# A change to a kernel

A Trainium2 kernel in raw Bass. Each change is traced through the code before it is run; then its result is given, and at the end why.

## The inputs

From the reference program:

~~~python
D_MODEL = 1024
BATCH = 1
SEQ = 1024
DEPTH = 2
N_MIXERS = 3
EPS = 1e-6
D_FF = 4 * D_MODEL
MLSTM_HEADS = 4
MLSTM_DV = D_MODEL // MLSTM_HEADS
MLSTM_DQK = MLSTM_DV // 2
MLSTM_CHUNK = 128
GATE_SOFTCAP = 15.0
MLSTM_QK = MLSTM_HEADS * MLSTM_DQK
MLSTM_IN = 2 * MLSTM_QK + 2 * D_MODEL + 2 * MLSTM_HEADS
DIFF_HEADS = 8
DIFF_DH = D_MODEL // (2 * DIFF_HEADS)
DIFF_DV = 2 * DIFF_DH
Q_BLOCK = 128
ROPE_THETA = 10000.0
SSD_INNER = 2 * D_MODEL
SSD_HEADDIM = 64
SSD_HEADS = SSD_INNER // SSD_HEADDIM
SSD_GROUPS = 8
SSD_STATE = 128
SSD_CONV = 4
SSD_CHUNK = 128
SSD_BC = SSD_GROUPS * SSD_STATE
SSD_CONV_DIM = SSD_INNER + 2 * SSD_BC
SSD_IN = SSD_INNER + SSD_CONV_DIM + SSD_HEADS
kernel_name = 'hybrid_mlstm_diffattn_ssd_trunk'
~~~

The reference program's inputs, by name, type and shape:

~~~text
x: float32 [1, 1024, 1024]
ln_mix: float32 [2, 1024]
ln_mlp: float32 [2, 1024]
w_up: float32 [2, 1024, 4096]
w_down: float32 [2, 4096, 1024]
ln_f: float32 [1024]
mlstm_w_in: float32 [1, 1024, 3080]
mlstm_b_gate: float32 [1, 8]
mlstm_norm: float32 [1, 1024]
mlstm_w_out: float32 [1, 1024, 1024]
diff_w_in: float32 [1, 1024, 3072]
diff_lam: float32 [1, 4, 64]
diff_norm: float32 [1, 128]
diff_w_out: float32 [1, 1024, 1024]
ssd_w_in: float32 [0, 1024, 6176]
ssd_conv_w: float32 [0, 4, 4096]
ssd_conv_b: float32 [0, 4096]
ssd_dt_bias: float32 [0, 32]
ssd_A_log: float32 [0, 32]
ssd_D: float32 [0, 32]
ssd_norm: float32 [0, 2048]
ssd_w_out: float32 [0, 2048, 1024]
~~~

## The kernel

This version passes the check below. Parts that the changes do not touch are left out, as marked.

~~~python
import math
import concourse.bass as bass
from concourse import mybir
from contextlib import ExitStack
import numpy as np
D = 1024
S = 1024
P = 128
NT = D // P
HALF = S // 2
NB = S // P
DFF = 4 * D
MH = 4
MV = D // MH
MQ = MV // 2
AH = 8
EPS = 1e-6
CAP = 15.0
NEG = -1e30
BATCHES = [-(-(m + 1) // 3) for m in range(NB)]
BEFORE = [sum(BATCHES[:m]) for m in range(NB)]
BATCH = sum(BATCHES)
RSQRT_LINKS = 9
FEED_AT = [(7, 0, 0), (3, 3, 3), (2, 2, 2), (1, 2, 2), (1, 2, 2), (0, 1, 1), (0, 1, 1), (0, 1, 1),
           (1, 3, 6)]
SWAP_AT = [2, 5]
MAP = [slice(0, 64), slice(64, 128)]
LAM_INIT = 0.8 - 0.6 * math.exp(-0.3 * 1)
def rope_constants():
    dh = D // (2 * AH)
    inv = (np.float32(10000.0) ** (-np.arange(0, dh, 2, dtype=np.float32) / np.float32(dh))).astype(np.float32)
    ang = np.arange(S, dtype=np.float32)[None, :] * inv[:, None]
    c, s = np.cos(ang), np.sin(ang)
    return (np.concatenate([c, c, c, c], 0).astype(np.float32),
            np.concatenate([-s, s, -s, s], 0).astype(np.float32))
class Chain:
    def __init__(self, engine, sem):
        self.engine, self.sem, self.base, self.n = engine, sem, 0, 0
    def link(self, ins):
        ins.then_inc(self.sem, 1)
        self.n += 1
        self.engine.wait_ge(self.sem, self.base + self.n)
    def turn(self, start, index, per):
        self.base, self.n = start + index * per, 0
    def straight(self, start):
        self.base, self.n = start, 0
class Feed:
    def __init__(self, do, total):
        self.do, self.total, self.at = do, total, 0
    def __call__(self, n):
        end = min(self.at + n, self.total)
        self.do(self.at, end)
        self.at = end
def trunk(nc, x, ln_mix, ln_mlp, w_up, w_down, ln_f, m_w_in, m_b, m_norm, m_w_out,
          a_w_in, a_lam, a_norm, a_w_out, cos_t, sin_t, out):
    f32, f32r, i32 = mybir.dt.float32, mybir.dt.float32r, mybir.dt.int32
    ALU, ACT, AX = mybir.AluOpType, mybir.ActivationFunctionType, mybir.AxisListType
    ds = bass.ds
    G_GATE = 0
    G_MIX = [1, 1 + 24 + 8 + 64]
    G_OUT = [g + 24 for g in G_MIX]
    G_MLP = [g + 8 for g in G_OUT]
    LATE = [MV // P, 1]
    EARLY = [NT - n for n in LATE]
    HID_OUT = [0, 2 * LATE[0] + 64]
    HID_MLP = [n + 2 * late for n, late in zip(HID_OUT, LATE)]
    hspill = nc.dram_tensor("hspill", [P, NT, S], f32, kind="Internal").ap()
    with ExitStack() as ctx:
        def sem(name):
            return ctx.enter_context(nc.semaphore(name))
        def sb(name, shape, dt=f32, stack=ctx):
            return stack.enter_context(nc.sbuf_tensor(name, shape, dt))
# ... lines 73 to 92 left out
        w_lo = sb("w_lo", [P, 2, NT, P], f32r)
        with ExitStack() as s:
            fin = sb("fin", [P, NT, S], stack=s)
            fout = sb("fout", [P, NT, D], stack=s)
        with ExitStack() as s:
            a_next = sb("a_next", [P, 3, S], stack=s)
            swap = sb("swap", [P, 2, S], stack=s)
            q_hi = sb("q_hi", [P, 2, S], f32r, stack=s)
# ... lines 101 to 106 left out
        one = (sb("one_hi", [P, NT, S], f32r), sb("one_lo", [P, NT, S], f32r))
        with ExitStack() as s:
            x_tok = sb("x_tok", [P, NB, D], stack=s)
        with ExitStack() as s:
            m_next = sb("m_next", [P, 4, S], stack=s)
            m_cur = sb("m_cur", [P, 4, S], stack=s)
# ... lines 113 to 117 left out
            cb = sb("cb", [P, 8, P], stack=s)
        two = (sb("two_hi", [P, NT, S], f32r), sb("two_lo", [P, NT, S], f32r))
        MIX_IN = [one, two]
        MLP_IN, MLP_HID = [two, one], [one, two]
        NORM_TO = [one, two, two, one]
        def flat(t):
            return t.rearrange("p a b -> p (a b)")
# ... lines 125 to 136 left out
        ROW = [0, 2, 1, 3, 4]
# ... lines 138 to 141 left out
        dps = ctx.enter_context(nc.psum_tensor("dps", [P, 2, HALF], f32))
        aps = ctx.enter_context(nc.psum_tensor("aps", [P, 4, HALF], f32))
        mps = ctx.enter_context(nc.psum_tensor("mps", [P, 2, HALF], f32))
# ... lines 145 to 152 left out
        half_done = sem("half_done")
        evac = sem("evac")
# ... lines 155 to 175 left out
        pool_rot, rot_ready, qk_hi, qk_ready = sem("pool_rot"), sem("rot_ready"), sem("qk_hi"), sem("qk_ready")
        q_lo_ready, q_repeated = sem("q_lo_ready"), sem("q_repeated")
        vt_done, vt_ready = sem("vt_done"), sem("vt_ready")
        s_done, max_ready, exp_done = sem("s_done"), sem("max_ready"), sem("exp_done")
# ... lines 180 to 186 left out
        def _(sp):
            def load_panel(g, slot, src):
                if g is not None:
                    sp.wait_ge(w_split, g - 2)
                sp.dma_start(w_raw[:, slot], src).then_inc(w_ld[slot], 16)
            def tiles(w, col):
                return w[:, ds(col, P)].rearrange("(t p) n -> p t n", p=P)
            x_v = x[0].rearrange("(n p) d -> p n d", p=P)
            def load_x(start, end):
                for d in range(start, end):
                    sp.dma_start(x_tok[:, :, d * P:(d + 1) * P],
                                 x_v[:, :, d * P:(d + 1) * P]).then_inc(x_ld[d], 16)
# ... lines 199 to 211 left out
            def mixer_loads(layer):
                def six(i, first=False):
                    g = G_MIX[layer] + 6 * i
                    for p in range(6):
                        if layer == 0:
# ... lines 217 to 222 left out
                        else:
                            w = a_w
                            col = (p % 3) * D + (2 * i + p // 3) * P
                        slot = (G_MIX[layer] + p) % 2
                        if first and layer == 0 and p < 2:
                            if p == 1:
                                load_x(3, NT)
                                sp.wait_ge(gate_split, 1)
                            load_panel(None, slot, tiles(w, col))
                        else:
                            load_panel(g + p, slot, tiles(w, col))
                        if first and p == 1:
                            sp.wait_ge(act_ready, 32 * layer + 16)
# ... lines 236 to 253 left out
            def mlp_loads(layer):
                g0 = G_MLP[layer]
                with sp.Fori(0, 4) as c:
                    with sp.Fori(0, 4) as i:
                        for p in range(2):
                            load_panel(g0 + 16 * c + 2 * i + p, (g0 + p) % 2,
                                       tiles(w_up[layer], c * D + i * (2 * P) + p * P))
                    with sp.Fori(0, 4) as i:
                        for p in range(2):
                            src = w_down[layer][ds(c * D, D), ds(i * (2 * P) + p * P, P)]
                            load_panel(g0 + 16 * c + 8 + 2 * i + p, (g0 + p) % 2,
                                       src.rearrange("(t p) n -> p t n", p=P))
# ... lines 266 to 275 left out
        def _(pool):
# ... lines 277 to 288 left out
            nc.gpsimd.affine_select(out=mask_qk[:, :], in_=mask_qk[:, :], compare_op=ALU.is_ge,
                                    fill=NEG, base=0, pattern=[[-1, P]],
                                    channel_multiplier=1).then_inc(const_ok, 1)
            def split(g, slot, use, first=False):
                pool.wait_ge(w_ld[slot], 16 * use)
                if not first:
                    pool.wait_ge(half_done, 2 * (g - 1))
                nc.gpsimd.tensor_tensor(w_hi[:, slot], w_raw[:, slot],
                                        ones[:, :].unsqueeze(1).broadcast_to([P, NT, P]),
                                        ALU.mult).then_inc(pool_chain, 1)
                pool.wait_ge(pool_chain, 4 + g)
                nc.gpsimd.tensor_tensor(w_lo[:, slot], w_raw[:, slot], w_hi[:, slot].bitcast(f32),
                                        ALU.subtract).then_inc(w_split, 1)
# ... lines 302 to 307 left out
            split(2, 0, 1)
            def pairs(start, end):
                with pool.Fori(0, (end - start) // 2) as i:
                    split(start + 2 * i, 1, i + (start + 1) // 2)
                    split(start + 1 + 2 * i, 0, i + (start + 1) // 2)
# ... lines 313 to 326 left out
            def rotate(hd, j):
                x, partner = a_next[:, j], swap[:, j]
                pool.wait_ge(swapped[j], 64 * hd + 64)
                nc.gpsimd.tensor_tensor(partner, partner, sinb[:, :], ALU.mult).then_inc(pool_rot, 1)
                nc.gpsimd.tensor_tensor(x, x, cosb[:, :], ALU.mult).then_inc(pool_rot, 1)
                pool.wait_ge(pool_rot, 4 * hd + 2 * j + 2)
                nc.gpsimd.tensor_tensor(x, x, partner, ALU.add).then_inc(rot_ready, 1)
            def attention_head(i, a, more=True):
                g = 3 * (a + 1) + G_MIX[1]
                for p in range(3):
                    if p < 2:
                        rotate(2 * i + a, p)
                    if more:
                        split(g + p + 6 * i, (g + p) % 2, (g + p + 1) // 2 + 3 * i)
# ... lines 341 to 358 left out
        def _(pe):
            def half_panel(g, slot, half, hi, lo, ready=None, base=0, hook=None):
                if half == 0:
                    pe.wait_ge(w_split, g)
                pe.wait_ge(evac, 2 * g + half - 1)
                for k in range(NT):
                    if ready is not None:
                        pe.wait_ge(ready, base + 2 * k + half + 1)
                    rh, rl = hi[:, k, half * HALF:(half + 1) * HALF], lo[:, k, half * HALF:(half + 1) * HALF]
                    nc.tensor.matmul(dps[:, half], w_hi[:, slot, k], rh, start=(k == 0), stop=False)
                    nc.tensor.matmul(dps[:, half], w_lo[:, slot, k], rh, start=False, stop=False)
                    last = nc.tensor.matmul(dps[:, half], w_hi[:, slot, k], rl, start=False,
                                            stop=(k == NT - 1))
                    if hook and k == 3:
                        hook()
                last.then_inc(half_done, 1)
            def dense(x_in, g0, slot0, start, end):
                for u in range(start, end):
                    p, half, k = u // 16, (u // 8) % 2, u % 8
                    g, slot = g0 + p, (slot0 + p) % 2
                    if k == 0:
                        if half == 0:
                            pe.wait_ge(w_split, g)
                        pe.wait_ge(evac, 2 * g + half - 1)
                    rh, rl = (t[:, k, half * HALF:(half + 1) * HALF] for t in x_in)
                    nc.tensor.matmul(dps[:, half], w_hi[:, slot, k], rh, start=(k == 0), stop=False)
                    nc.tensor.matmul(dps[:, half], w_lo[:, slot, k], rh, start=False, stop=False)
                    last = nc.tensor.matmul(dps[:, half], w_hi[:, slot, k], rl, start=False, stop=(k == NT - 1))
                    if k == NT - 1:
                        last.then_inc(half_done, 1)
            def sum_squares(e):
                pe.wait_ge(act_ready, 16 * (e + 1))
                if e == 0:
                    pe.wait_ge(x_added, 2 * (NT - 1))
                for j in range(NB):
                    last = nc.tensor.matmul(mps[:, 0, j:j + 1], acc[:, j // 4, (j % 4) * P:(j % 4 + 1) * P],
                                            ones[:, 0:1], start=True, stop=True)
                last.then_inc(ss_done, 1)
            def broadcast_rstd(e):
                pe.wait_ge(rstd_ready, e + 1)
                for j in range(NB):
                    last = nc.tensor.matmul(aps[:, j // 4, (j % 4) * P:(j % 4 + 1) * P],
                                            rstd[:, j:j + 1].broadcast_to([P, P]), ident[:, :],
                                            start=True, stop=True)
                last.then_inc(bc_done, 1)
            def first_panel(g, e):
                half_panel(g, g % 2, 0, *NORM_TO[e], act_ready, 16 * e)
                sum_squares(e)
                half_panel(g, g % 2, 1, *NORM_TO[e], act_ready, 16 * e,
                           hook=lambda: broadcast_rstd(e))
            def panels(g, slot0, n, hi, lo, ready=None, base=0, skip=0):
                for p in range(skip, n):
                    for half in range(2):
                        half_panel(g + p, (slot0 + p) % 2, half, hi, lo,
                                   ready if p == 0 else None, base)
            def mlp(layer):
                g0, e = G_MLP[layer], 2 * layer + 1
                s0 = g0 % 2
                A, H = MLP_IN[layer], MLP_HID[layer]
                first_panel(g0, e)
                panels(g0, s0, 2, *A, skip=1)
                with pe.Fori(1, 4) as i:
                    panels(g0 + 2 * i, s0, 2, *A)
                def down(c):
                    g = g0 + 16 * c + 8
                    panels(g, s0, 2, *H, ready=hid_ready, base=HID_MLP[layer] + 16 * c)
                    with pe.Fori(1, 4) as i:
                        panels(g + 2 * i, s0, 2, *H)
                with pe.Fori(0, 3) as c:
                    down(c)
                    with pe.Fori(0, 4) as i:
                        panels(g0 + 16 * (c + 1) + 2 * i, s0, 2, *A)
                down(3)
            def out_tile(layer, half, k):
                g, slot, (hi, lo) = G_OUT[layer], G_OUT[layer] % 2, MIX_IN[layer]
                rh, rl = hi[:, k, half * HALF:(half + 1) * HALF], lo[:, k, half * HALF:(half + 1) * HALF]
                nc.tensor.matmul(dps[:, half], w_hi[:, slot, k], rh, start=(k == 0), stop=False)
                nc.tensor.matmul(dps[:, half], w_lo[:, slot, k], rh, start=False, stop=False)
                return nc.tensor.matmul(dps[:, half], w_hi[:, slot, k], rl, start=False, stop=(k == NT - 1))
            def early_tile(layer, k):
                if 0 <= k < EARLY[layer]:
                    if k == 0:
                        pe.wait_ge(w_split, G_OUT[layer])
                        pe.wait_ge(evac, 2 * G_OUT[layer])
                    pe.wait_ge(y_early, EARLY[0] * layer + k + 1)
                    for half in range(2):
                        out_tile(layer, half, k)
            def out_product(layer):
                g = G_OUT[layer]
                for half in range(2):
                    for k in range(EARLY[layer], NT):
                        pe.wait_ge(hid_ready, HID_OUT[layer] + LATE[layer] * half + k - EARLY[layer] + 1)
                        last = out_tile(layer, half, k)
                    last.then_inc(half_done, 1)
                panels(g, g % 2, 2, *MIX_IN[layer], skip=1)
                with pe.Fori(1, 4) as i:
                    panels(g + 2 * i, g % 2, 2, *MIX_IN[layer])
            pe.wait_ge(const_ok, 4)
            for s in range(NT + 2):
# ... lines 458 to 484 left out
            sum_squares(0)
            half_panel(G_MIX[0], G_MIX[0] % 2, 0, *one, hook=lambda: broadcast_rstd(0))
            half_panel(G_MIX[0], G_MIX[0] % 2, 1, *one)
            def gate_transposes():
                pe.wait_ge(gate_act, 2)
                for c in range(NB):
                    last = nc.tensor.transpose(aps[:, c // 4, (c % 4) * P:(c % 4 + 1) * P],
                                               g_out[:, c * P:(c + 1) * P], ident[:, :])
                last.then_inc(gt_done, 1)
            def mlstm_core(hd, feed, early=lambda s: None):
                feed(8)
                pe.wait_ge(rowsel_ready, 2 * hd + 1)
                for half in range(2):
                    last = nc.tensor.matmul(aps[:, half], ones[:, :], rowsel[:, half], start=True, stop=True)
                last.then_inc(rb_done, 1)
                pe.wait_ge(rowsel_ready, 2 * hd + 2)
                for half in range(2):
                    last = nc.tensor.matmul(aps[:, 2 + half], ones[:, :], selrow[:, half * HALF:(half + 1) * HALF],
                                            start=True, stop=True)
                last.then_inc(rb_done, 1)
                feed(4)
                pe.wait_ge(nm_ready, hd + 1)
                for s in range(NB + 1):
                    if s < NB:
# ... lines 509 to 516 left out
                        nc.tensor.matmul(aps[:, b, 3 * P:4 * P], mk_cur[:, tok], mq_cur[:, tok],
                                         start=True, stop=True).then_inc(a_done, 1)
                        feed(3)
                    if s >= 1:
# ... lines 521 to 523 left out
                        pe.wait_ge(st_ready, 9 * hd + c + 1)
                        if c >= 2:
                            pe.wait_ge(num_out, n - 1)
                        nc.tensor.matmul(aps[:, 2 + b, 0:MV + 1], pm[:, b], vt[:, b], start=True, stop=False)
                        nc.tensor.matmul(aps[:, 2 + b, 0:MV + 1], qs[:, b], st[:, b], start=False, stop=True)
                        nc.tensor.matmul(mps[:, 0, 0:MV + 1], kw[:, b], vt[:, b],
                                         start=True, stop=True).then_inc(n_done, 1)
                        feed(2 if s < NB else 20)
                        early(s)
                pe.wait_ge(hy_ready, hd + 1)
                for j in range(2):
                    for c in range(NB):
                        last = nc.tensor.transpose(aps[:, 2 * j + c // 4, (c % 4) * P:(c % 4 + 1) * P],
                                                   hn[:, c, j * P:(j + 1) * P], ident[:, :])
                last.then_inc(hy_done, 1)
            panels(G_MIX[0], G_MIX[0] % 2, 6, *one, skip=1)
            gate_transposes()
            with pe.Fori(0, MH - 1) as hd:
                feed = Feed(lambda u, v: dense(one, G_MIX[0] + 6 * (hd + 1), G_MIX[0] % 2, u, v), 6 * 16)
                mlstm_core(hd, feed)
                feed(6 * 16)
            mlstm_core(MH - 1, lambda n: None, lambda s: early_tile(0, s - (NB + 1 - EARLY[0])))
            out_product(0)
            mlp(0)
            def scores(hd, m, first=False):
                n = 8 * hd + m
                w = max(P * (m + 1), 2 * P)
                for c in range(2):
                    if not first:
                        pe.wait_ge(exp_done, 2 * (n - 1) + c + 1)
                    rows_ = slice(m * P, (m + 1) * P)
                    for o in range(0, w, HALF):
                        e = max(min(w, o + HALF), o + 2 * P)
                        to = aps[:, 2 * c + o // HALF, 0:e - o]
                        nc.tensor.matmul(to, q_hi[:, c, rows_], k_st[:, c, o:e], start=True, stop=False)
                        last = nc.tensor.matmul(to, q_lo[:, c, rows_], k_st[:, c, o:e],
                                                start=False, stop=True)
                    last.then_inc(s_done, 1)
            def attention_start(hd, feed, first=False):
                pe.wait_ge(q_repeated, 64 * hd + 64)
                pe.wait_ge(qk_ready, hd + 1)
                scores(hd, 0, first)
                feed(3 * 16)
                if not first:
                    attention_end(hd - 1)
                    pe.wait_ge(oy_out, 2 * hd)
                pe.wait_ge(evac, 2 * (G_MIX[1] + 3 * hd + 3))
                for n in range(NB):
                    last = nc.tensor.transpose(mps[:, n // 4, (n % 4) * P:(n % 4 + 1) * P],
                                               a_next[:, 2, n * P:(n + 1) * P], ident[:, :])
                last.then_inc(vt_done, 1)
            def attention_end(hd):
                pe.wait_ge(on_ready, hd + 1)
                for n in range(NB):
                    last = nc.tensor.transpose(mps[:, n // 4, (n % 4) * P:(n % 4 + 1) * P],
                                               o8[:, n], ident[:, :])
                last.then_inc(oy_done, 1)
            def attention_core(hd, feed, early):
                feed(FEED_AT[0][0])
                for s in range(1, NB + 1):
                    if s < NB:
                        scores(hd, s)
                    feed(FEED_AT[s][0])
                    m, n = s - 1, 8 * hd + s - 1
                    pe.wait_ge(comb_ready, n + 1)
                    if m == 0:
                        pe.wait_ge(vt_ready, hd + 1)
                    else:
                        pe.wait_ge(o_out, n)
                    for t in range(BATCHES[m]):
                        u = BEFORE[m] + t
                        if u >= 2:
                            pe.wait_ge(t_out, BATCH * hd + u - 1)
                        for j in range(3 * t, min(3 * t + 3, m + 1)):
                            last = nc.tensor.transpose(mps[:, u % 2, (j % 3) * P:(j % 3 + 1) * P],
                                                       ee[:, 0, j * P:(j + 1) * P], ident[:, :])
                        last.then_inc(t_done, 1)
                    feed(FEED_AT[s][1])
                    pe.wait_ge(t_out, BATCH * hd + BEFORE[m] + BATCHES[m])
                    for j in range(m + 1):
                        last = nc.tensor.matmul(mps[:, 0, 3 * P:4 * P], at[:, j],
                                                vtok[:, j], start=(j == 0), stop=(j == m))
                    last.then_inc(pv_done, 1)
                    feed(FEED_AT[s][2])
                    early(s)
            first_panel(G_MIX[1], 2)
            panels(G_MIX[1], G_MIX[1] % 2, 3, *two, skip=1)
            def one_head(i, a):
                g, slot = G_MIX[1] + 6 * i + 3 * (a + 1), (G_MIX[1] + 3 * (a + 1)) % 2
                feed = Feed(lambda u, v: dense(two, g, slot, u, v), 3 * 16)
                attention_core(2 * i + a, feed, lambda s: None)
                attention_start(2 * i + a + 1, feed)
            attention_start(0, lambda n: None, first=True)
            with pe.Fori(0, AH // 2 - 1) as i:
                for a in range(2):
                    one_head(i, a)
            one_head(AH // 2 - 1, 0)
            attention_core(AH - 1, lambda n: None, lambda s: early_tile(1, s - (NB + 1 - EARLY[1])))
            attention_end(AH - 1)
            out_product(1)
            mlp(1)
            sum_squares(4)
            for n in range(NB):
                for j in range(2):
                    if n >= 2:
                        pe.wait_ge(f_out, 2 * (n - 2) + j + 1)
                    for d in range(4):
                        last = nc.tensor.transpose(aps[:, 2 * (n % 2) + j, d * P:(d + 1) * P],
                                                   fin[:, 4 * j + d, n * P:(n + 1) * P], ident[:, :])
                    last.then_inc(ft_done, 1)
        @block.scalar
        def _(act):
            for j in range(2):
                act.dma_start(gbias[32 * j:32 * j + MH, 0:1],
                              m_b[0, MH * j:MH * (j + 1)].rearrange("(p t) -> p t", t=1)).then_inc(const_ld, 16)
            act.dma_start(lam[:, :, :], a_lam[0].partition_broadcast(P)).then_inc(const_ld, 16)
            act.wait_ge(gain_ready, 1)
            def emit(e, d, half, n, ready, value):
                cut = slice(half * HALF, (half + 1) * HALF)
                act.wait_ge(ready, value)
                if e == 0 and n >= 4:
                    act.wait_ge(x_added, n - 3)
                elif e > 0:
                    act.wait_ge(act_ready, n - 1)
                src = h[:, d, cut]
                nc.scalar.activation((acc if e == 0 and d == 0 else sq)[:, half], src, ACT.Square)
                to = fin if e == 4 else NORM_TO[e][0]
                nc.scalar.activation(to[:, d, cut], src, ACT.Copy,
                                     scale=gain[:, ROW[e], d:d + 1]).then_inc(emit_hi, 1)
            ch = Chain(act, act_chain)
            def split_y(layer):
                if layer == 0:
                    act.wait_ge(y_out, 4 * MH)
                else:
                    act.wait_ge(oy_out, 2 * AH)
                for half in range(2):
                    for t in range(EARLY[layer], NT):
                        cut = slice(half * HALF, (half + 1) * HALF)
                        nc.scalar.activation(MIX_IN[layer][0][:, t, cut], h[:, t, cut], ACT.Copy).then_inc(ysplit, 1)
            def emissions(e, g):
                for d in range(NT):
                    for half in range(2):
                        emit(e, d, half, 16 * e + 2 * d + half,
                             evac, 2 * (g + d) + half + 1)
            def mlp(layer):
                g0 = G_MLP[layer]
                def up(c, f, u):
                    for half in range(2):
                        n = 64 * layer + 16 * c + 2 * f + half
                        act.wait_ge(evac, 2 * (g0 + 16 * c + f) + half + 1)
                        act.wait_ge(hid_ready, HID_MLP[layer] + 16 * c + 2 * f + half - 1)
                        cut = slice(half * HALF, (half + 1) * HALF)
                        nc.scalar.activation(MLP_HID[layer][0][:, ds(f, 1), cut], relu[:, half:half + 1], ACT.Square)
                        nc.scalar.activation(sq[:, half], relu[:, half], ACT.Square).then_inc(sq_ready, 1)
                with act.Fori(0, 4) as c:
                    with act.Fori(0, 4) as i:
                        for p in range(2):
                            up(c, 2 * i + p, p)
# ... lines 682 to 700 left out
            def mlstm_core(hd):
                g = G_MIX[0] + 6 * hd
                act.wait_ge(evac, 2 * (g + 6))
                nc.scalar.activation(mo[:, :, :], mo[:, :, :], ACT.Sigmoid).then_inc(sig_ready, 1)
                act.wait_ge(nm_ready, hd + 1)
                for s in range(NB + 1):
# ... lines 707 to 717 left out
                    if s >= 1:
# ... lines 719 to 721 left out
                        nc.scalar.activation(mps[:, 1, b * MV:(b + 1) * MV], aps[:, 2 + b, 0:MV], ACT.Square,
                                             accum_out=small[:, 3, c:c + 1]).then_inc(num_out, 1)
            with act.Fori(0, MH) as hd:
                mlstm_core(hd)
            split_y(0)
            emissions(1, G_OUT[0])
            mlp(0)
            act.wait_ge(half_done, 2 * G_MIX[1])
            act.dma_start(cosb[:, :], cos_t).then_inc(cs_ld, 16)
            act.dma_start(sinb[:, :], sin_t).then_inc(cs_ld, 16)
            def swap_halves(hd, j):
                act.wait_ge(evac, 2 * (G_MIX[1] + 3 * hd + j + 1))
                for q, r in enumerate([32, 0, 96, 64]):
                    act.dma_start(swap[32 * q:32 * q + 32, j], a_next[r:r + 32, j]).then_inc(swapped[j], 16)
            def split_qk(hd):
                act.wait_ge(rot_ready, 2 * hd + 1)
                for c in range(2):
                    nc.scalar.activation(q_hi[MAP[c], c], a_next[MAP[c], 0], ACT.Copy).then_inc(qk_hi, 1)
                act.wait_ge(rot_ready, 2 * hd + 2)
                for c in range(2):
                    nc.scalar.activation(k_st[MAP[c], c], a_next[MAP[c], 1], ACT.Copy).then_inc(qk_hi, 1)
            def repeat_q(hd):
                act.wait_ge(qk_hi, 4 * hd + 2)
                for c in range(2):
                    act.dma_start(q_hi[MAP[1 - c], c].bitcast(f32), q_hi[MAP[c], c].bitcast(f32)).then_inc(q_repeated, 16)
                act.wait_ge(q_lo_ready, hd + 1)
                for c in range(2):
                    act.dma_start(q_lo[MAP[1 - c], c].bitcast(f32), q_lo[MAP[c], c].bitcast(f32)).then_inc(q_repeated, 16)
            def exponentials(hd, m):
                n, w = 8 * hd + m, P * (m + 1)
                for c in range(2):
                    act.wait_ge(max_ready, 2 * n + c + 1)
                    if m >= 1 and c == 0:
                        act.wait_ge(t_done, BATCH * hd + BEFORE[m])
                    nc.scalar.activation(ee[:, c, 0:w], flat(aps[:, 2 * c:2 * c + 2])[:, 0:w],
                                         ACT.Exp, bias=small[:, 7 + c, m:m + 1],
                                         accum_out=small[:, 9 + c, m:m + 1]).then_inc(exp_done, 1)
            def attention_start(hd):
                exponentials(hd, 0)
                act.wait_ge(vt_done, hd + 1)
                for j in range(2):
                    last = nc.scalar.activation(vtok[:, 4 * j:4 * j + 4],
                                                mps[:, j].rearrange("p (n d) -> p n d", d=P), ACT.Copy)
                last.then_inc(vt_ready, 1)
            def attention_core(hd, more):
                for s in range(1, NB + 1):
                    m, n = s - 1, 8 * hd + s - 1
                    for t in range(BATCHES[m]):
                        u = BEFORE[m] + t
                        k = min(3, m + 1 - 3 * t)
                        act.wait_ge(t_done, BATCH * hd + u + 1)
                        if m >= 1 and t == 0:
                            act.wait_ge(pv_done, n)
                        nc.scalar.activation(at[:, 3 * t:3 * t + k],
                                             mps[:, u % 2, 0:k * P].rearrange("p (n d) -> p n d", d=P),
                                             ACT.Copy).then_inc(t_out, 1)
                    if s < NB:
                        exponentials(hd, s)
                    elif more:
                        split_qk(hd + 1)
                    b = m % 2
                    act.wait_ge(pv_done, n + 1)
                    nc.scalar.activation(o8[:, m], mps[:, 0, 3 * P:4 * P], ACT.Copy,
                                         scale=small[:, 11, m:m + 1])
                    nc.scalar.activation(acc[:, b, 0:P], mps[:, 0, 3 * P:4 * P], ACT.Square,
                                         scale=small[:, 11, m:m + 1],
                                         accum_out=small[:, 3, m:m + 1]).then_inc(o_out, 1)
                    if s in SWAP_AT and more:
                        swap_halves(hd + 1, SWAP_AT.index(s))
                if more:
                    repeat_q(hd + 1)
                    attention_start(hd + 1)
# ... lines 794 to 797 left out
            attention_start(0)
            with act.Fori(0, AH - 1) as hd:
                attention_core(hd, True)
            attention_core(AH - 1, False)
            split_y(1)
            emissions(3, G_OUT[1])
            mlp(1)
        @block.vector
        def _(dve):
# ... lines 807 to 823 left out
            def rsqrt(v, y, t):
                ch.link(nc.vector.tensor_scalar(y.bitcast(i32), v.bitcast(i32), -0.5, float(0x5F3759DF),
                                                ALU.mult, ALU.add))
                for step in range(3):
                    ch.link(nc.vector.tensor_tensor(t, y, y, ALU.mult))
                    ch.link(nc.vector.scalar_tensor_tensor(t, t, -0.5, v, ALU.mult, ALU.mult))
                    last = nc.vector.scalar_tensor_tensor(y, t, 1.5, y, ALU.add, ALU.mult)
                    if step < 2:
                        ch.link(last)
                return last
            def norm(e):
                dve.wait_ge(ss_done, e + 1)
                ch.link(nc.vector.tensor_scalar(small[:, 0], mps[:, 0, 0:NB], 1.0 / D, EPS, ALU.mult, ALU.add))
                rsqrt(small[:, 0], rstd[:, :], small[:, 1]).then_inc(rstd_ready, 1)
                if e < 4:
                    dve.wait_ge(bc_done, e + 1)
                    nc.vector.tensor_copy(rstd_bc[:, 0], aps[:, 0])
                    ch.link(nc.vector.tensor_copy(rstd_bc[:, 1], aps[:, 1]))
            def take(g, half, dst, scale=1.0):
                dve.wait_ge(half_done, 2 * g + half + 1)
                nc.vector.scalar_tensor_tensor(dst, dps[:, half], scale, rstd_bc[:, half], ALU.mult,
                                               ALU.mult).then_inc(evac, 1)
            def add_h(g, d, half):
                cut = slice(half * HALF, (half + 1) * HALF)
                dve.wait_ge(half_done, 2 * g + half + 1)
                nc.vector.tensor_tensor(h[:, d, cut], h[:, d, cut], dps[:, half:half + 1] if
                                        isinstance(d, bass.DynSlice) else dps[:, half],
                                        ALU.add).then_inc(evac, 1)
            def split_y(layer):
                hi, lo = MIX_IN[layer]
                for half in range(2):
                    for t in range(EARLY[layer], NT):
                        n = LATE[layer] * half + t - EARLY[layer]
                        cut = slice(half * HALF, (half + 1) * HALF)
                        dve.wait_ge(ysplit, 2 * LATE[0] * layer + n + 1)
                        nc.vector.tensor_tensor(lo[:, t, cut], h[:, t, cut],
                                                hi[:, t, cut].bitcast(f32),
                                                ALU.subtract).then_inc(hid_ready, 1)
            def out_product(layer):
                nc.vector.memset(acc[:, :, :], 0.0)
                for d in range(NT):
                    dve.wait_ge(reloaded, 16 * (8 * layer + NT))
                    for half in range(2):
                        add_h(G_OUT[layer] + d, d, half)
                        emit(2 * layer + 1, d, half, 16 * (2 * layer + 1) + 2 * d + half)
            def mlp(layer):
                g0 = G_MLP[layer]
                def up(c, f):
                    for half in range(2):
                        g = g0 + 16 * c + f
                        cut = slice(half * HALF, (half + 1) * HALF)
                        dve.wait_ge(half_done, 2 * g + half + 1)
                        nc.vector.scalar_tensor_tensor(relu[:, half], dps[:, half], 0.0, rstd_bc[:, half],
                                                       ALU.max, ALU.mult).then_inc(evac, 1)
                        dve.wait_ge(sq_ready, 64 * layer + 16 * c + 2 * f + half + 1)
                        hi, lo = MLP_HID[layer]
                        nc.vector.tensor_tensor(lo[:, ds(f, 1), cut], sq[:, half:half + 1],
                                                hi[:, ds(f, 1), cut].bitcast(f32),
                                                ALU.subtract).then_inc(hid_ready, 1)
                norm(2 * layer + 1)
                with dve.Fori(0, 4) as i:
                    for p in range(2):
                        up(0, 2 * i + p)
                with dve.Fori(0, 3) as c:
                    with dve.Fori(0, 4) as i:
                        for p in range(2):
                            for half in range(2):
                                add_h(g0 + 16 * c + 8 + 2 * i + p, ds(2 * i + p, 1), half)
                    with dve.Fori(0, 4) as i:
                        for p in range(2):
                            up(c + 1, 2 * i + p)
# ... lines 895 to 923 left out
            norm(0)
            def mlstm_takes(hd, start, end):
                dsts = [(m_next[:, 0], 1.0), (m_next[:, 1], 1.0), (m_next[:, 2], 1.0),
                        (m_next[:, 3], MQ ** -0.5), (mo[:, 0], 1.0), (mo[:, 1], 1.0)]
                for u in range(start, end):
                    if u % 8 == 7:
                        (dst, scale), half = dsts[u // 16], (u // 8) % 2
                        take(G_MIX[0] + 6 * hd + u // 16, half, dst[:, half * HALF:(half + 1) * HALF], scale)
            for half in range(2):
                z = g_z[0:32 + MH, half * HALF:(half + 1) * HALF]
# ... lines 934 to 959 left out
            for c in range(NB):
                if c in (3, 6):
                    mlstm_takes(0, 8 * (c // 3 + 2), 8 * (c // 3 + 3))
                ch.link(nc.vector.tensor_tensor_scan(out=g_m[:, chunk[c]], data0=g_g[:, chunk[c]],
                                                     data1=g_g[:, chunk[c]], initial=mst[:, c:c + 1],
                                                     op0=ALU.max, op1=ALU.max))
                end = slice((c + 1) * P - 1, (c + 1) * P)
                ch.link(nc.vector.tensor_tensor(mst[:, c + 1:c + 2], g_m[:, end], g_nb[:, end], ALU.subtract))
                nc.vector.tensor_scalar(g_astate[:, chunk[c]], g_m[:, chunk[c]], mst[:, c:c + 1], None,
                                        ALU.subtract)
                nc.vector.tensor_scalar(g_akey[:, chunk[c]], g_g[:, chunk[c]], g_m[:, end], None,
                                        ALU.subtract)
            nc.vector.tensor_tensor(g_afloor, g_nb, g_m, ALU.subtract).then_inc(gate_dve, 1)
# ... lines 973 to 979 left out
            def mlstm_core(hd, feed):
                dve.wait_ge(evac, 2 * (G_MIX[0] + 6 * hd + 4))
                nc.vector.tensor_scalar(flat(rowsel[:, :, :]), rows, ident[:, ds(hd, 1)], None,
                                        ALU.mult).then_inc(rowsel_ready, 1)
# ... lines 984 to 1017 left out
                dve.wait_ge(num_out, 8 * hd + 8)
                den = hn[:, :, MV]
                ch.link(nc.vector.scalar_tensor_tensor(small[:, 7], den, -1.0, den, ALU.mult, ALU.max))
                ch.link(nc.vector.tensor_tensor(small[:, 7], small[:, 7],
                                                cols[:, 1, :, ds(hd, 1)].rearrange("p a b -> p (a b)"), ALU.max))
                ch.link(nc.vector.reciprocal(small[:, 8], small[:, 7]))
                ch.link(nc.vector.tensor_tensor(small[:, 9], small[:, 8], small[:, 8], ALU.mult))
                ch.link(nc.vector.tensor_tensor(small[:, 9], small[:, 9], small[:, 3], ALU.mult))
                ch.link(nc.vector.tensor_scalar(small[:, 4], small[:, 9], 1.0 / MV, EPS, ALU.mult, ALU.add))
                ch.link(rsqrt(small[:, 4], small[:, 10], small[:, 5]))
                ch.link(nc.vector.tensor_tensor(small[:, 10], small[:, 10], small[:, 8], ALU.mult))
                nc.vector.tensor_tensor(hn[:, :, 0:MV], hn[:, :, 0:MV],
                                        small[:, 10].unsqueeze(2).broadcast_to([P, NB, MV]),
                                        ALU.mult).then_inc(hy_ready, 1)
                dve.wait_ge(hy_done, hd + 1)
                dve.wait_ge(sig_ready, hd + 1)
                dve.wait_ge(spilled, 16)
                for j in range(2):
                    for half in range(2):
                        cut = slice(half * HALF, (half + 1) * HALF)
                        nc.vector.scalar_tensor_tensor(h[:, ds(2 * hd + j, 1), cut].rearrange("p a b -> p (a b)"),
                                                       aps[:, 2 * j + half], mgain[:, ds(2 * hd + j, 1)],
                                                       mo[:, j, cut], ALU.mult, ALU.mult).then_inc(y_out, 1)
                dve.wait_ge(y_out, 4 * hd + 4)
            PER_HEAD = 9 + RSQRT_LINKS
            dve.wait_ge(gate_act, 2)
            start = ch.base + ch.n
            with dve.Fori(0, MH - 1) as hd:
                ch.turn(start, hd, PER_HEAD)
                feed = Feed(lambda u, v: mlstm_takes(hd + 1, u, v), 6 * 16)
                mlstm_core(hd, feed)
                assert ch.n == PER_HEAD
                feed(6 * 16)
            ch.straight(start + PER_HEAD * (MH - 1))
            mlstm_core(MH - 1, lambda n: None)
            split_y(0)
            out_product(0)
            mlp(0)
            dve.wait_ge(lam_exp, 1)
            ch.link(nc.vector.tensor_tensor(lamc[:, 2:3], lamc[:, 1:2], lamc[:, 0:1], ALU.subtract))
            ch.link(nc.vector.tensor_scalar(lamc[:, 0:1], lamc[:, 2:3], -LAM_INIT, None, ALU.add))
            norm(2)
            def attention_takes(hd, start, end):
                for u in range(start, end):
                    if u % 8 == 7:
                        j, half = u // 16, (u // 8) % 2
                        take(G_MIX[1] + 3 * hd + j, half, a_next[:, j, half * HALF:(half + 1) * HALF],
                             64 ** -0.5 if j == 0 else 1.0)
            def split_qk(hd):
                for c in range(2):
                    dve.wait_ge(qk_hi, 4 * hd + c + 1)
                    last = nc.vector.tensor_tensor(q_lo[MAP[c], c], a_next[MAP[c], 0],
                                                   q_hi[MAP[c], c].bitcast(f32), ALU.subtract)
                last.then_inc(q_lo_ready, 1)
                for c in range(2):
                    dve.wait_ge(qk_hi, 4 * hd + c + 3)
                    last = nc.vector.tensor_tensor(k_st[MAP[1 - c], c], a_next[MAP[c], 1],
                                                   k_st[MAP[c], c].bitcast(f32), ALU.subtract)
                last.then_inc(qk_ready, 1)
            def mask_and_max(hd, m):
                n, w = 8 * hd + m, P * (m + 1)
                for c in range(2):
                    dve.wait_ge(s_done, 2 * n + c + 1)
                    diag = aps[:, 2 * c + m // 4, (m % 4) * P:(m % 4 + 1) * P]
                    ch.link(nc.vector.tensor_tensor(diag, diag, mask_qk[:, :], ALU.add))
                    nc.vector.tensor_reduce(small[:, 7 + c, m:m + 1], flat(aps[:, 2 * c:2 * c + 2])[:, 0:w],
                                            AX.X, ALU.max, negate=True).then_inc(max_ready, 1)
            def combine(hd, m):
                n, w = 8 * hd + m, P * (m + 1)
                dve.wait_ge(exp_done, 2 * n + 2)
                nc.vector.reciprocal(small[:, 11, m:m + 1], small[:, 9, m:m + 1])
                ch.link(nc.vector.reciprocal(small[:, 0, m:m + 1], small[:, 10, m:m + 1]))
                ch.link(nc.vector.tensor_scalar(small[:, 1, m:m + 1], small[:, 0, m:m + 1],
                                                small[:, 9, m:m + 1], lamc[:, 0:1], ALU.mult, ALU.mult))
                nc.vector.scalar_tensor_tensor(ee[:, 0, 0:w], ee[:, 1, 0:w], small[:, 1, m:m + 1],
                                               ee[:, 0, 0:w], ALU.mult, ALU.add).then_inc(comb_ready, 1)
            def attention_core(hd, feed, more):
                feed(FEED_AT[0][0])
                for s in range(1, NB):
                    mask_and_max(hd, s)
                    combine(hd, s)
                    feed(sum(FEED_AT[s]))
                if more:
                    split_qk(hd + 1)
                dve.wait_ge(o_out, 8 * hd + 8)
                ch.link(nc.vector.tensor_scalar(small[:, 4], small[:, 3], 1.0 / (D // AH), EPS, ALU.mult,
                                                ALU.add))
                ch.link(rsqrt(small[:, 4], small[:, 2], small[:, 5]))
                nc.vector.tensor_tensor(o8, o8, small[:, 2].unsqueeze(2).broadcast_to([P, NB, P]),
                                        ALU.mult).then_inc(on_ready, 1)
                if more:
                    mask_and_max(hd + 1, 0)
                dve.wait_ge(oy_done, hd + 1)
                dve.wait_ge(spilled, 32)
                for half in range(2):
                    nc.vector.tensor_scalar(flat(h[:, ds(hd, 1), half * HALF:(half + 1) * HALF]),
                                            mps[:, half], again[:, 0:1], None, ALU.mult).then_inc(oy_out, 1)
                if more:
                    feed(3 * 16)
                    combine(hd + 1, 0)
            attention_takes(0, 0, 2 * 16)
            split_qk(0)
            attention_takes(0, 2 * 16, 3 * 16)
            mask_and_max(0, 0)
            combine(0, 0)
            PER_HEAD = 2 + 4 * NB + RSQRT_LINKS
            start = ch.base + ch.n
            with dve.Fori(0, AH - 1) as hd:
                ch.turn(start, hd, PER_HEAD)
                feed = Feed(lambda u, v: attention_takes(hd + 1, u, v), 3 * 16)
                attention_core(hd, feed, True)
                assert ch.n == PER_HEAD
            ch.straight(start + PER_HEAD * (AH - 1))
            attention_core(AH - 1, lambda n: None, False)
            split_y(1)
            out_product(1)
            mlp(1)
            norm(4)
            dve.wait_ge(rstd_ready, 5)
            for n in range(NB):
                for j in range(2):
                    dve.wait_ge(ft_done, 2 * n + j + 1)
                    nc.vector.tensor_scalar(fout[:, n, j * HALF:(j + 1) * HALF], aps[:, 2 * (n % 2) + j],
                                            rstd[:, n:n + 1], None, ALU.mult).then_inc(f_out, 1)
_INS = ["x", "ln_mix", "ln_mlp", "w_up", "w_down", "ln_f", "mlstm_w_in", "mlstm_b_gate", "mlstm_norm",
        "mlstm_w_out", "diff_w_in", "diff_lam", "diff_norm", "diff_w_out"]
def kernel(**inputs):
    import concourse.bacc as _bacc
    from concourse.bass_utils import run_bass_kernel_spmd as _run
    nc = _bacc.Bacc("TRN2", target_bir_lowering=False, num_devices=1)
    arrays, args = {}, []
    given = [(n, np.ascontiguousarray(inputs[n])) for n in _INS]
    given += list(zip(("rope_cos", "rope_sin"), rope_constants()))
    for name, a in given:
        arrays[f"in_{name}"] = a
        args.append(nc.dram_tensor(f"in_{name}", a.shape, mybir.dt.from_np(a.dtype), kind="ExternalInput").ap())
    args.append(nc.dram_tensor("out", (1, S, D), mybir.dt.float32, kind="ExternalOutput").ap())
    trunk(nc, *args)
    return _run(nc, [arrays], core_ids=[0]).results[0]["out"]
~~~

## The check

Each version is built for the chip and then run in the instruction-level simulator with its race detector on. The run must end, and the outputs must be finite and agree with the reference within bounds. A version can fail by a data race, a semaphore race, a deadlock, NaN or inf, wrong values, a read of memory that it has not written, or a refusal by the build. The simulator fills memory that was never written with NaN and refuses most reads of bytes that still belong to an earlier tile.

## Change 1, to the kernel above

~~~diff
--- before.py
+++ after.py
@@ -21,9 +21,11 @@
 BEFORE = [sum(BATCHES[:m]) for m in range(NB)]
 BATCH = sum(BATCHES)
 RSQRT_LINKS = 9
-FEED_AT = [(7, 0, 0), (3, 3, 3), (2, 2, 2), (1, 2, 2), (1, 2, 2), (0, 1, 1), (0, 1, 1), (0, 1, 1),
-           (1, 3, 6)]
-SWAP_AT = [2, 5]
+FEED_AT = [(4, 0, 0), (2, 3, 2), (2, 2, 2), (1, 2, 2), (1, 2, 2), (0, 2, 1), (1, 2, 1), (1, 2, 1),
+           (1, 4, 4)]
+FEED = 3 * 16
+assert sum(map(sum, FEED_AT[:NB])) < 40
+SWAP_AT = [1, 3]
 MAP = [slice(0, 64), slice(64, 128)]
 LAM_INIT = 0.8 - 0.6 * math.exp(-0.3 * 1)
 def rope_constants():
@@ -563,7 +565,7 @@
                 pe.wait_ge(q_repeated, 64 * hd + 64)
                 pe.wait_ge(qk_ready, hd + 1)
                 scores(hd, 0, first)
-                feed(3 * 16)
+                feed(FEED)
                 if not first:
                     attention_end(hd - 1)
                     pe.wait_ge(oy_out, 2 * hd)
@@ -607,17 +609,17 @@
                     feed(FEED_AT[s][2])
                     early(s)
             first_panel(G_MIX[1], 2)
-            panels(G_MIX[1], G_MIX[1] % 2, 3, *two, skip=1)
-            def one_head(i, a):
-                g, slot = G_MIX[1] + 6 * i + 3 * (a + 1), (G_MIX[1] + 3 * (a + 1)) % 2
-                feed = Feed(lambda u, v: dense(two, g, slot, u, v), 3 * 16)
+            panels(G_MIX[1], G_MIX[1] % 2, 4, *two, skip=1)
+            def one_head(i, a, total=FEED):
+                g = G_MIX[1] + 3 * (a + 1) + 1
+                feed = Feed(lambda u, v: dense(two, g + 6 * i, g % 2, u, v), total)
                 attention_core(2 * i + a, feed, lambda s: None)
                 attention_start(2 * i + a + 1, feed)
             attention_start(0, lambda n: None, first=True)
             with pe.Fori(0, AH // 2 - 1) as i:
                 for a in range(2):
                     one_head(i, a)
-            one_head(AH // 2 - 1, 0)
+            one_head(AH // 2 - 1, 0, total=2 * 16)
             attention_core(AH - 1, lambda n: None, lambda s: early_tile(1, s - (NB + 1 - EARLY[1])))
             attention_end(AH - 1)
             out_product(1)
@@ -1057,11 +1059,12 @@
             ch.link(nc.vector.tensor_tensor(lamc[:, 2:3], lamc[:, 1:2], lamc[:, 0:1], ALU.subtract))
             ch.link(nc.vector.tensor_scalar(lamc[:, 0:1], lamc[:, 2:3], -LAM_INIT, None, ALU.add))
             norm(2)
-            def attention_takes(hd, start, end):
+            def attention_takes(p0, j0, start, end):
                 for u in range(start, end):
                     if u % 8 == 7:
-                        j, half = u // 16, (u // 8) % 2
-                        take(G_MIX[1] + 3 * hd + j, half, a_next[:, j, half * HALF:(half + 1) * HALF],
+                        p, half = u // 16, (u // 8) % 2
+                        j = (j0 + p) % 3
+                        take(G_MIX[1] + p0 + p, half, a_next[:, j, half * HALF:(half + 1) * HALF],
                              64 ** -0.5 if j == 0 else 1.0)
             def split_qk(hd):
                 for c in range(2):
@@ -1113,21 +1116,23 @@
                     nc.vector.tensor_scalar(flat(h[:, ds(hd, 1), half * HALF:(half + 1) * HALF]),
                                             mps[:, half], again[:, 0:1], None, ALU.mult).then_inc(oy_out, 1)
                 if more:
-                    feed(3 * 16)
                     combine(hd + 1, 0)
-            attention_takes(0, 0, 2 * 16)
+                    feed(FEED)
+            attention_takes(0, 0, 0, 3 * 16)
             split_qk(0)
-            attention_takes(0, 2 * 16, 3 * 16)
+            attention_takes(0, 0, 3 * 16, 4 * 16)
             mask_and_max(0, 0)
             combine(0, 0)
+            def one_head(hd, total=FEED):
+                attention_core(hd, Feed(lambda u, v: attention_takes(3 * hd + 4, 1, u, v), total), True)
             PER_HEAD = 2 + 4 * NB + RSQRT_LINKS
             start = ch.base + ch.n
-            with dve.Fori(0, AH - 1) as hd:
+            with dve.Fori(0, AH - 2) as hd:
                 ch.turn(start, hd, PER_HEAD)
-                feed = Feed(lambda u, v: attention_takes(hd + 1, u, v), 3 * 16)
-                attention_core(hd, feed, True)
+                one_head(hd)
                 assert ch.n == PER_HEAD
-            ch.straight(start + PER_HEAD * (AH - 1))
+            ch.straight(start + PER_HEAD * (AH - 2))
+            one_head(AH - 2, total=2 * 16)
             attention_core(AH - 1, lambda n: None, False)
             split_y(1)
             out_product(1)
~~~

### Trace

1. The diff, hunk by hunk.
 - Constants: `FEED_AT` gets new values, `FEED = 48`, an assertion on `sum(map(sum, FEED_AT[:NB])) < 40`, `SWAP_AT = [1, 3]` (DMA into `swap`, semaphore `swapped`).
 - PE `attention_start`: `feed(3 * 16)` becomes `feed(FEED)`.
 - PE layer 1: `panels(..., 4, ...)`; `one_head` starts its dense panels one later; the last head has `total=2 * 16`. Touches `dps`, `w_hi`/`w_lo` slots, `w_split`, `evac`, `half_done`.
 - DVE `attention_takes(p0, j0, start, end)`: new panel index and `a_next` slot.
 - DVE driver: `combine(hd + 1, 0)` before `feed(FEED)`; takes 0..48, `split_qk(0)`, take 48..64; loop bound `AH - 2` plus one straight head.

2. Panel count. Write G for `G_MIX[1]` = 97. PE computes panels 0 to 3 first. `one_head(i, a)` has g = G + 3(a+1) + 1 + 6i, so head hd feeds panels 3hd+4, +5, +6. Heads 0 to 5 cover 4 to 21; head 6 with 32 units covers 22 and 23. The total is 24, which meets `G_OUT = g + 24`. DVE uses p0 = 3·hd+4 with the same totals: its loop runs hd 0 to 5, then `one_head(AH - 2, total=2 * 16)`. The sides agree.

3. Column order. SP loads `col = (p % 3) * D + (2 * i + p // 3) * P`, so panel n is q, k or v by n%3. DVE takes j = (1+p)%3 for panel 3hd+4+p: p=0 gives 1 (k), p=1 gives 2 (v), p=2 gives 0 (q of head hd+2, scaled by `64 ** -0.5`). Initially p0=0, j0=0, units 48..63 give p=3, j=0: head 1's q, also scaled. All destinations are right.

4. Weight slots. The pool uses slot `(g + p) % 2` by absolute panel. PE passes `g % 2` with 6i even, and `dense` adds p. Panel 4: g=101, slot 1; pool for panel 101: slot 1. They match.

5. Does the take of the next q overwrite `a_next[:, 0]` while it is still needed? DVE's feed before `split_qk(hd + 1)` ends at 4+7+6+5+5+3+4+4 = 38. Takes fire at units 7, 15, 23, 31, 39, 47, so only k and v (31 is the last) are taken by then. `split_qk` on DVE waits `qk_hi` at `4 * hd + c + 1` and `+ 3`, so ACT's reads are finished; ACT waited on `rot_ready`, the pool on `swapped`, so rotation and swap DMAs are finished too. Units 39 and 47 come in the later `feed(FEED)`. For the start, take 48..64 follows `split_qk(0)`. DVE's own earlier read and later write run in its strict FIFO, and the Trainium skill's VectorE page has the next op not start until the pipe empties. A read-before-write is safe there; the stale case it warns of is read-after-write.

6. The other two slots. k of head hd+1 is written at units 7 and 15 in core hd; k of head hd was consumed by `split_qk(hd)`, one core earlier. v of hd+1 is written at units 23 and 31 after `half_done` from PE matmuls issued after the transposes of `a_next[:, 2]` in `attention_start(hd)`; the Trainium skill's TensorE page says matmuls complete in program order. PE's wait `evac >= 2 * (G_MIX[1] + 3 * hd + 3)` still names v of the head being started: head 1 needs panel 5, taken at unit 31 of core 0. No overwrite.

7. Swap timing. At s=1 ACT does `swap_halves(hd + 1, 0)`, waiting for evac of panel 3hd+3. That panel is head 1's initial extra take, or unit 47 of the previous core: done before the core begins. At s=3 it waits for panel 3hd+4, unit 15. DVE's cumulative feed is 11 after s=1 and 17 after s=2, so take 15 sits at DVE's s=2. PE's cumulative end of s=2 is also 17. ACT is then at the end of s=3, and nothing up to PE's s=2 end needs it to be further. `swap[:, j]` was last read by `rotate(hd, j)`, whose `rot_ready` ACT awaited in `split_qk(hd)`. No race, and `swapped` cannot be met by a mixed head because the older 64 were consumed before the new issue.

8. Is there a cycle with the pool, which was not changed? `attention_head` for head h does rotate(h,0), split(3h+3), rotate(h,1), split(3h+4), split(3h+5). PE in core hd now needs panel 3hd+6 at unit 32: that is the split after rotate(hd+1,0).
 - rotate(hd+1,0) needs the s=1 swap: available.
 - split(3hd+6) needs `half_done >= 2 * (g - 1)`, that is panel 3hd+4 finished, unit 15 of the same core.
 - rotate(hd+1,1) needs the s=3 swap; split(3hd+7) needs panel 3hd+5 (unit 31); split(3hd+8) needs panel 3hd+6, finished in `attention_start(hd+1)`.
 - PE core hd+1 unit 0 needs 3hd+7, unit 16 needs 3hd+8: both are ahead of rotate(hd+2,0).
 At the start, panel 3 needs rotate(0,0), which needs evac of panel 0. SP waits `w_split >= g - 2`. No cycle. The pool's driver, lines 341 to 358, and ACT's opening, 794 to 797, are left out; no printed line in them is altered.

9. PE against DVE on `dps`. Cumulative PE feeds: start 4; s1 6, 9, 11; s2 13, 15, 17; s3 18, 20, 22; s4 23, 25, 27; s5 27, 29, 30; s6 31, 33, 34; s7 35, 37, 38; s8 39, 43, 47. Unit 16 (s2 end) needs take 7, in DVE's s=1. Unit 24 (s4) needs take 15, s=2. Unit 32 (s6) needs take 23, DVE's s=4 (27). Unit 40 (s8) needs take 31, DVE's s=6 (34). DVE at step s waits only for PE units below the same cumulative count, done by PE's step s, which requires `comb_ready` of m=s-1 and ACT's copies, both earlier. No loop of waits.

10. The moved `combine(hd + 1, 0)`. It waits `exp_done`, from ACT after `repeat_q` and `max_ready`; `mask_and_max(hd + 1, 0)` precedes it, and PE's `scores(hd+1, 0)` comes before PE's remaining feed. PE's unit 47 does not wait for take 39 or 47: units 32 and 40 needed takes 23 and 31. The next core's unit 0 waits evac 2g-1, take 39, which follows `combine`; that combine needs nothing later from PE. Closes.

11. Chain count. Per head: 7 steps plus the moved pair give 32 links, 1 + 9 + 1 more, equal to `2 + 4 * NB + RSQRT_LINKS` = 43; takes link nothing. `ch.straight(start + PER_HEAD * (AH - 2))` then runs head 6 and head 7 on. The counts continue exactly.

12. Last head and the `two` buffer. Head 6's feeds stop at 32, so `split_qk(7)` finds k and v of head 7; its q is panel 21, from core 5. `attention_start(7)` waits evac 2(G+24), met at take 31. `split_early`, which writes `MIX_IN[1]`, is not shown, so its wait cannot be read; the final dense panel now ends no later in the head sequence, so a `half_done` order is not weakened. New operands are the old slices with other indices; `Feed` with an ended range is empty. `FEED` and `Feed` are different names; 38 < 40 satisfies the assertion.

13. Weighing. No fault was found. The riskiest new access is the take of head hd+2's q into `a_next[:, 0]` while head hd+1's q is in use; it is closed by the feed stopping at 38 before `split_qk(hd + 1)` with `dve.wait_ge(qk_hi, 4 * hd + c + 3)`. The remaining doubt is in the left-out pool and ACT lines. The forecast is that the version passes.

Verdict before the run: it passes the check (chance of passing: 88 in 100).

### Result

The version failed with a data race.

~~~text
RaceCondition: Single-core race (core 0)
WRITE(a_next) without proper synchronization with prior op READ(a_next) which is DVE instruction #685, but this WRITE is only synchronized with DVE instructions through #683.
Prior Instruction I-8357 : DVE TensorTensor wait:S[qk_hi]>=1 out=[dt.float32r@q_lo_set:[[2048, 64], [1, 1024]]] in=[dt.float32@a_next_set:[[3072, 64], [1, 1024]], dt.float32@q_hi_set:[[2048, 64], [1, 1024]]] op=AluOpType.subtract 
Current Instruction I-8365 : DVE TensorScalarPtr wait:S[half_done]>=201 out=[dt.float32@a_next_set:[[3072, 128], [1, 512]]] in=[dt.float32@dps_set:[[1024, 128], [1, 512]], 0.125, dt.float32@rstd_bc_set:[[1024, 128], [1, 512]]] op0=AluOpType.mult reverse0=False op1=AluOpType.mult reverse1=False apply_transpose=False is_tensor_scalar_addr=False is_scalar_tensor_tensor=True is_tensor_tensor_scan=False negate_second_output=False  update:S[evac]++1
~~~

## Trying a fix

The current instruction waits `half_done` >= 201 = 2 * 100 + 0 + 1: the take of panel 3, half 0, head 1's q into `a_next[:, 0]`, scaled 0.125. The prior one, DVE #685, is the first subtraction of `split_qk(0)`; it reads `a_next[MAP[0], 0]` after `qk_hi` >= 1. The change put `attention_takes(0, 0, 3 * 16, 4 * 16)` directly behind `split_qk(0)`, where the old take wrote slot 2. Step 5 named this pair and relied on DVE's queue order, but the take is ordered only after DVE work through #683; `qk_hi` covers ACT's reads, not DVE's own. A wait on a DVE completion is needed. `q_lo_ready` rises on the second q subtraction, so 1 covers both reads. Inside `attention_core`, chain links stand between every `split_qk` and the next take of slots 0 and 1, so only this place lacks it.

~~~diff
--- before.py
+++ after.py
@@ -1121,4 +1121,5 @@
             attention_takes(0, 0, 0, 3 * 16)
             split_qk(0)
+            dve.wait_ge(q_lo_ready, 1)
             attention_takes(0, 0, 3 * 16, 4 * 16)
             mask_and_max(0, 0)
~~~

The wait puts both halves of the panel 3 take behind both q subtractions. `q_lo_ready` is raised by DVE just before, so no other engine can hold the wait back and no cycle arises; no semaphore count or chain total changes. Slots 1 and 2 are untouched by this take. The remaining risk is a second fault hidden by the first, likely in the earlier swaps or in the left-out pool and ACT lines, whose printed waits appear sufficient. Chance of passing: 85 in 100.

The patched version passed the check.

The run confirms that the `q_lo_ready` wait before the startup take satisfies the detector and that no second fault in the simulator lay behind the first; the patched version was not run on a chip. The patch cures the fault with a real completion wait. It keeps the whole change. The count that it waits for is raised by the second q subtraction, so it does not ask for either k subtraction to have finished. No other printed place needs mending.

## Why change 1 failed

The rule comes from the message: for the race detector, queue order on DVE alone does not order a read with a later write. A wait or an explicit drain must cover the read's own completion.

In the passing kernel the later q takes followed `s_done`, which PE signals only after `qk_ready`, and DVE's own chain links. The changed loop keeps that protection.

On a chip, probably only the checker objects (not run). By the held-instruction model of the Trainium skill's VectorE page, the c = 1 subtraction starts in another quadrant, so it starts only after the c = 0 one has finished; the following k subtraction, back in quadrant 0, likewise holds for c = 1.

The trace in hindsight. Step 5 went wrong. It met this very pair, "For the start, take 48..64 follows `split_qk(0)`", and closed it with "A read-before-write is safe there", resting on the strict FIFO and the pipe drain. The VectorE page calls that drain a start-to-start gap and "not" a data-visibility fence, and the check runs a race detector that wants a wait or an explicit drain. In the failing version `q_lo_ready` and `qk_ready` are awaited by other engines only.

Step 13 repeats the error by closing the risk with `dve.wait_ge(qk_hi, 4 * hd + c + 3)`, which orders ACT's copies and no DVE read. The in-loop take that it names is ordered, but by `mask_and_max(hd + 1, 0)`, through `s_done` and its chain link. The startup take precedes `mask_and_max(0, 0)` and lacks both; comparing the two places would have shown the fault.

To carry over. When a change moves a write to a buffer next to an earlier read of it on the same VectorE queue, look for an explicit drain or a wait that cannot pass before the read has completed, in the startup code as well as in the loop. The increment may be the read's own or that of a later compute instruction on the same queue, as a chain link is; a wait on another engine's semaphore counts only if that increment is itself ordered after the read's completion.
